# A change to a kernel

A Trainium2 kernel in Tile. Each change is traced through the code before it is run; then its result is given, and at the end why.

## The inputs

From the reference program:

~~~python
D_MODEL = 1024
BATCH = 1
SEQ = 512
DEPTH = 1
CHUNK = 64
HEAD_DIM = 64
N_BRANCH = 4
BRANCH_WIDTH = D_MODEL // N_BRANCH
CONV_WIDTH = 3
SC_WIDTH = BRANCH_WIDTH
SB_HEADS = BRANCH_WIDTH // HEAD_DIM
SB_WIDTH = SB_HEADS * HEAD_DIM
SB_BLOCK = 128
RW_HEADS = BRANCH_WIDTH // HEAD_DIM
RW_WIDTH = RW_HEADS * HEAD_DIM
RW_DECAY_LORA = 64
RW_A_LORA = 64
RW_GATE_LORA = 128
RW_GN_EPS = 64e-5
RW_DECAY_SCALE = math.exp(-0.5)
SG_GROUPS = 4
SG_WIDTH = BRANCH_WIDTH
SG_GROUP_WIDTH = SG_WIDTH // SG_GROUPS
SG_CHUNK = 128
D_FF = ((8 * D_MODEL // 3 + 127) // 128) * 128
RMS_EPS = 1e-6
LN_EPS = 1e-5
SC_OFF = 0
SB_OFF = SC_OFF + 3 * SC_WIDTH
RW_OFF = SB_OFF + 3 * SB_WIDTH
RW_COLS = 3 * RW_WIDTH + RW_DECAY_LORA + RW_A_LORA + RW_GATE_LORA
SG_OFF = RW_OFF + RW_COLS
GATE_OFF = SG_OFF + 2 * SG_WIDTH
IN_COLS = GATE_OFF + N_BRANCH * D_MODEL
kernel_name = "hybrid_gated_parallel_streaming_encoder"
~~~

The reference program's inputs, by name, type and shape:

~~~text
x: float32 [1, 512, 1024]
mix_norm_g: float32 [1, 1024]
w_in: float32 [1, 1024, 7168]
gate_b: float32 [1, 4096]
sc_conv_w: float32 [1, 3, 256]
sc_out: float32 [1, 256, 1024]
sb_out: float32 [1, 256, 1024]
rw_mu: float32 [1, 1024]
rw_w0: float32 [1, 256]
rw_w2: float32 [1, 64, 256]
rw_a0: float32 [1, 256]
rw_a2: float32 [1, 64, 256]
rw_g2: float32 [1, 128, 256]
rw_k_k: float32 [1, 256]
rw_k_a: float32 [1, 256]
rw_r_k: float32 [1, 4, 64]
rw_gn_g: float32 [1, 256]
rw_gn_b: float32 [1, 256]
rw_out: float32 [1, 256, 1024]
sg_ln_g: float32 [1, 256]
sg_ln_b: float32 [1, 256]
sg_w: float32 [1, 4, 128, 128]
sg_b: float32 [1, 4, 128]
sg_out: float32 [1, 256, 1024]
w_o: float32 [1, 1024, 1024]
ffn_norm_g: float32 [1, 1024]
w_up: float32 [1, 1024, 5632]
ffn_conv_w: float32 [1, 3, 5632]
w_down: float32 [1, 2816, 1024]
final_norm_g: float32 [1024]
~~~

## The kernel

This version passes the check below. Parts that the changes do not touch are left out, as marked.

~~~python
import math
from contextlib import ExitStack
import concourse.bass as bass
import concourse.tile as tile
from concourse import mybir
from concourse.masks import make_identity
from concourse._compat import with_exitstack
F32 = mybir.dt.float32
F32R = mybir.dt.float32r
AF = mybir.ActivationFunctionType
ALU = mybir.AluOpType
AX = mybir.AxisListType
P = 128
T = 512
D = 1024
NT = T // P
KT = D // P
DFF = 2816
FT = DFF // P
RMS_EPS = 1e-6
LN_EPS = 1e-5
GN_EPS = 64e-5
DECAY = math.exp(-0.5)
NEG = -1.0e30
NRA, NWA = 4, 7
NWB = 9
NACT = 8
YA, YB, YC, YD, YE, YF, YG, YH = 6, 16, 32, 20, 15, 5, 11, 3
Y1 = 3
YS = 2
WN = 19
WN2 = 5
ND = 3
FN = 4
NWARM = 12
WO = 10
LAST = ((0, 512), (512, 768), (768, 1024))
FC = 384
# ... lines 39 to 47 left out
):
    nc = tc.nc
    vec, act, pe, pool, sp = nc.vector, nc.scalar, nc.tensor, nc.gpsimd, nc.sync
    const = ctx.enter_context(tc.tile_pool(name="const", bufs=1))
    wA = ctx.enter_context(tc.tile_pool(name="wA", bufs=1))
    hpool = ctx.enter_context(tc.tile_pool(name="hpool", bufs=1))
    psum = ctx.enter_context(tc.tile_pool(name="psum", bufs=4, space=bass.MemoryType.PSUM))
    small = ctx.enter_context(tc.tile_pool(name="small", bufs=4))
    dram = ctx.enter_context(tc.tile_pool(name="dram", bufs=1, space=bass.MemoryType.DRAM))
    def open_pool(name, side="left"):
        st = ExitStack()
        p = st.enter_context(tc.tile_pool(name=name, bufs=1, side=side, reuse_waits="tile"))
        return p, st
    def bank(tag="mm"):
        return psum.tile([P, 512], F32, tag=tag, name=tag, bufs=4)
    npool, nst = open_pool("npool", "right")
    one = npool.tile([1, P], F32, name="one")
    vec.memset(one, 1.0)
    ones_f = npool.tile([P, P], F32, name="ones_f")
    vec.memset(ones_f, 1.0)
    g_row = npool.tile([KT, P], F32, name="g_row")
    eps = const.tile([P, 1], F32, name="eps")
# ... lines 70 to 72 left out
    def load_x(tt):
        xx = npool.tile([P, D], F32, tag="x0", name="x0", bufs=4)
        sp.dma_start(out=xx, in_=x[0, tt * P:(tt + 1) * P, :])
        x0.append(xx)
# ... lines 77 to 79 left out
    ident = const.tile([P, P], F32, name="ident")
    make_identity(nc, ident)
    def split(src, hi, lo, eng=vec):
        act.copy(hi, src)
        eng.tensor_tensor(out=lo, in0=src, in1=hi.bitcast(F32), op=ALU.subtract)
    wslots = [(wA, NRA, NWA)] * NWA
    n_piece = [0]
    def load_piece(k, parts):
        wp_, nr, nh = wslots[n_piece[0] % len(wslots)]
        n_piece[0] += 1
        raw = wp_.tile([P, 512], F32, tag="raw", name="raw", bufs=nr)
        hi = wp_.tile([P, 512], F32R, tag="whi", name="whi", bufs=nh)
        lo = wp_.tile([P, 512], F32R, tag="wlo", name="wlo", bufs=nh)
        rv = raw.rearrange("p (k c) -> p k c", k=k)
        for (sl, src) in parts:
            sp.dma_start(out=rv[:, :, sl], in_=src)
        return (raw, hi, lo), (hi.rearrange("p (k c) -> p k c", k=k), lo.rearrange("p (k c) -> p k c", k=k))
    def piece(k, parts):
        raw_hi_lo, hl = load_piece(k, parts)
        split(*raw_hi_lo)
        return hl
    def rows_of(w):
        return w.rearrange("(k p) c -> p k c", p=P)
    w_in_v = rows_of(w_in[0])
    w_up_v = rows_of(w_up[0])
    def col_unit(w, *cols, get=piece):
        n = 256 // len(cols)
        return [get(2, [(slice(n * i, n * i + n), w[:, 2 * h:2 * h + 2, c:c + n]) for i, c in enumerate(cols)]) for h in range(w.shape[1] // 2)]
    def row_unit(w, i):
        return [piece(1, [(slice(0, 512), w[:, i:i + 1, 512 * h:512 * h + 512])]) for h in range(2)]
    threads = {}
    def spawn(thread, gen):
        threads.setdefault(thread, []).append([gen, 0])
    def step(thread):
        while threads.get(thread):
            it = threads[thread][0]
            if it[1] > 0:
                it[1] -= 1
                return
            try:
                it[1] = (next(it[0]) or 1) - 1
                return
            except StopIteration:
                threads[thread].pop(0)
    def tick():
        for thread in list(threads):
            step(thread)
    def finish(thread, steps=None):
        while threads.get(thread) and steps != 0:
            threads[thread][0][1] = 0
            step(thread)
            steps = None if steps is None else steps - 1
    def mm3(ps, sh, sl, mh, ml, first, last):
        pe.matmul(ps, lhsT=sh, rhs=mh, start=first, stop=False)
        pe.matmul(ps, lhsT=sh, rhs=ml, start=False, stop=False)
        pe.matmul(ps, lhsT=sl, rhs=mh, start=False, stop=last)
        tick()
    hH = hpool.tile([P, KT, T], F32R, tag="hH", name="hH")
    hL = hpool.tile([P, KT, T], F32R, tag="hL", name="hL")
    def half_of(hf):
        return slice(512 * hf, 512 * hf + 512)
    def norm_sums(ss, xs, sq, hf):
        act.activation(out=sq[:, half_of(hf)], in_=xs[:, half_of(hf)], func=AF.Square, accum_out=ss[:, hf:hf + 1])
    def norm_factor(ss):
        s1 = small.tile([P, 1], F32, tag="s1", name="s1")
        vec.tensor_tensor(out=s1, in0=ss[:, 0:1], in1=ss[:, 1:2], op=ALU.add)
        rt = small.tile([P, 1], F32, tag="rt", name="rt")
        act.activation(out=rt, in_=s1, func=AF.Sqrt, scale=1.0 / D, bias=eps)
        rs = small.tile([P, 1], F32, tag="rs", name="rs")
        vec.reciprocal(out=rs, in_=rt)
        return rs
    def norm_start(np_, bufs=2):
        return (small.tile([P, 4], F32, tag="ss", name="ss"), np_.tile([P, D], F32, tag="sq", name="sq", bufs=1), np_.tile([P, D], F32, tag="xn", name="xn", bufs=bufs))
    def norm_to_h(np_, xs, gb, st, tt, early, wait=1, tag="mm"):
        ss, sq, xn = st
        rs = norm_factor(ss)
        if early:
            dg = np_.tile([P, P], F32, tag="diag", name="diag", bufs=2)
# ... lines 158 to 172 left out
    def gain(xn, xs, gb, hf):
        vec.tensor_tensor(out=xn[:, half_of(hf)], in0=xs[:, half_of(hf)], in1=gb[hf], op=ALU.mult)
# ... lines 175 to 179 left out
    gT_mix = npool.tile([P, KT, 1], F32, name="gT_mix")
    mix_rs, mix_pt = {}, {}
    def mix_stats(tt):
        ss, sq, _ = norm_start(npool)
        for hf in range(2):
            norm_sums(ss, x0[tt], sq, hf)
        mix_rs[tt] = norm_factor(ss)
    def mix_gain(tt, half):
        hf_ = npool.tile([P, 4, P], F32, tag="hf", name="hf", bufs=4)
        vec.tensor_tensor(out=hf_, in0=mix_pt[tt, half].rearrange("p (k t) -> p k t", k=4),
                          in1=gT_mix[:, half * 4:half * 4 + 4, :].broadcast_to([P, 4, P]), op=ALU.mult)
        return hf_, hH[:, half * 4:half * 4 + 4, tt * P:(tt + 1) * P], hL[:, half * 4:half * 4 + 4, tt * P:(tt + 1) * P]
# ... lines 192 to 200 left out
    stackA = npool.tile([P, P], F32, name="stackA")
    pool.memset(stackA, 0.0)
    r0 = 0
    def row_load(nm, src, n):
        nonlocal r0
        rows[nm] = r0
        sp.dma_start(out=stackA[r0:r0 + n, :], in_=src)
        r0 += n
# ... lines 209 to 222 left out
    stackB = npool.tile([P, P], F32, name="stackB")
    sp.dma_start(out=stackB, in_=fcw[0:P])
    with tc.manual_schedule(engines={mybir.EngineType.PE, mybir.EngineType.Activation, mybir.EngineType.DVE}):
        for tt in range(2):
            mix_stats(tt)
            dg = npool.tile([P, P], F32, tag="diag", name="diag", bufs=2)
# ... lines 229 to 242 left out
        split(*first[3][0], pool)
        vec.tensor_tensor(out=s0[2], in0=s0[0], in1=s0[1].bitcast(F32), op=ALU.subtract)
        split(*s1)
        s0, s1 = mix_gain(0, 1), mix_gain(1, 1)
        split(*s0)
        split(*s1)
        for tt in range(2, 4):
            mix_stats(tt)
            mix_xn[tt] = npool.tile([P, D], F32, tag="xn", name="xn", bufs=2)
            act.mul(mix_xn[tt], x0[tt], mix_rs[tt])
    def mix_rest():
        yield WN
        for tt in range(2, 4):
            for half in range(2):
                mix_pt[tt, half] = pt = bank("wk")
                for k in range(4):
                    ks = slice((half * 4 + k) * P, (half * 4 + k + 1) * P)
                    pe.transpose(out=pt[:, k * P:(k + 1) * P], in_=mix_xn[tt][:, ks], identity=ident)
                split(*mix_gain(tt, half))
            yield WN2
# ... lines 263 to 265 left out
    vecs = const.tile([P, 2 * P], F32, name="vecs")
    def col(nm, i):
        j = rows[nm] + i
        return vecs[:, j:j + 1]
    def ffc(k, i):
        r = k * 2 * FT + i
        return vecs[:, P + r:P + r + 1] if r < P else col("ffc", r - P)
    def turn_vectors():
        pv = bank("wk")
        pe.transpose(out=pv[:, 0:P], in_=stackA, identity=ident)
        pe.transpose(out=pv[:, P:2 * P], in_=stackB, identity=ident)
        vec.tensor_copy(vecs, pv[:, 0:2 * P])
        yield 2
    def gemm2(u):
        ps = [bank(), bank()]
        for ci, kt in [(ci, kt) for h in range(4) for ci in range(2) for kt in range(2 * h, 2 * h + 2)]:
            hi, lo = u[kt // 2]
            cs = slice(ci * P, (ci + 1) * P)
            mm3(ps[ci], hi[:, kt % 2, cs], lo[:, kt % 2, cs], hH[:, kt, :], hL[:, kt, :], kt == 0, kt == KT - 1)
        return ps
    def gemm2_halves(units, between):
        ps = [[bank(), bank()] for _ in units]
        for t2_ in range(2):
            t_ = slice(256 * t2_, 256 * t2_ + 256)
            for u, pu in zip(units, ps):
                for ci, kt in [(ci, kt) for h in range(4) for ci in range(2) for kt in range(2 * h, 2 * h + 2)]:
                    hi, lo = u[kt // 2]
                    cs = slice(ci * P, (ci + 1) * P)
                    mm3(pu[ci][:, t_], hi[:, kt % 2, cs], lo[:, kt % 2, cs], hH[:, kt, t_], hL[:, kt, t_], kt == 0, kt == KT - 1)
            if t2_ == 0:
                between()
        return ps
    ypool, yst = open_pool("ypool")
    yH, yL = {}, {}
    def y_split(br, j, src):
        tg, nb = {"a": ("yab", 2), "b": ("yab", 2), "c": ("yc", 2), "d": ("yd", 2)}[br]
        y = ypool.tile([P, 2, T], F32R, tag=tg, name="y", bufs=nb)
        yH[br, j], yL[br, j] = y[:, 0, :], y[:, 1, :]
        split(src, yH[br, j], yL[br, j])
    def mixed(ps, mi, nm, bufs=1):
        zs = rp.tile([P, T + 1], F32, tag="zs", name="zs", bufs=2)
        pool.memset(zs[:, 0:1], 0.0)
        act.copy(zs[:, 1:T + 1], ps)
        d = rp.tile([P, T], F32, tag="zd", name="zd")
        vec.tensor_tensor(out=d, in0=zs[:, 0:T], in1=zs[:, 1:T + 1], op=ALU.subtract)
        zm = rp.tile([P, T], F32, tag=nm, name=nm, bufs=bufs)
        vec.scalar_tensor_tensor(out=zm, in0=d, scalar=col("mu", mi), in1=zs[:, 1:T + 1], op0=ALU.mult, op1=ALU.add)
        return zm
    def c8(ap):
        return ap.rearrange("p (c t) -> p c t", t=64)
    def c42(ap):
        return ap.rearrange("p (q e t) -> p q e t", e=2, t=64)
    UB = [64, 0]
    AC = [0, 64]
    RC = [64, 0]
    scr = [dram.tile([8 * P, 16], F32, tag=f"scr{j}", name="scr") for j in range(2)]
    scr2 = [dram.tile([2, 8 * P, 16], F32, tag=f"scr2{j}", name="scr2") for j in range(2)]
    stage = [0]
    def rwkv_half(j, lora, xg, zk, zr, zv):
# ... lines 325 to 327 left out
        def t2(tag, nm=None, bufs=1):
            return (rt if tag in ("u0", "bo", "gT") else rp).tile([P, T], F32, tag=tag, name=nm or tag, bufs=bufs)
        def inst(tag, nm):
            return (rt if tag in ("u0", "abT") else rp).tile([P, 8, 64], F32, tag=tag, name=nm)
        def parts_of(src):
            qH = rp.tile([P, T], F32R, tag="tJ", name="qH")
            qL = rp.tile([P, T], F32R, tag="qL", name="qL")
            split(src, qH, qL)
            def head_sum(ps):
                for n, q_ in enumerate((qH, qL)):
                    pe.matmul(ps, lhsT=hones_r, rhs=q_, start=n == 0, stop=n == 1)
            return head_sum
# ... lines 340 to 350 left out
        vec.tensor_tensor_scan(out=cs, data0=scan_m.rearrange("p c t -> p (c t)"), data1=sg, initial=0.0, op0=ALU.mult, op1=ALU.add)
# ... lines 352 to 360 left out
        vec.tensor_scalar(out=ssm, in0=pss, scalar1=1e-24, scalar2=None, op0=ALU.max)
        wp = rp.tile([P, 8, 65], F32, tag="wp", name="wp", bufs=2)
# ... lines 363 to 369 left out
        k2 = t2("tK", "k2")
        vec.tensor_scalar(out=k2, in0=aa, scalar1=1.0, scalar2=col("k_a", j), op0=ALU.subtract, op1=ALU.mult)
        vec.scalar_tensor_tensor(out=k2, in0=k2, scalar=1.0, in1=zk, op0=ALU.add, op1=ALU.mult)
        rk = t2("tI", "rk")
        vec.scalar_tensor_tensor(out=rk, in0=zr, scalar=col("r_k", j), in1=k2, op0=ALU.mult, op1=ALU.mult)
# ... lines 375 to 379 left out
        vec.scalar_tensor_tensor(out=t1, in0=y0, scalar=-0.5, in1=ssm, op0=ALU.mult, op1=ALU.mult)
        vec.tensor_tensor(out=t1, in0=t1, in1=y0, op=ALU.mult)
        kkn = t2("tJ", "kkn")
        vec.scalar_tensor_tensor(out=kkn, in0=zk, scalar=col("k_k", j), in1=y0, op0=ALU.mult, op1=ALU.mult)
        vec.scalar_tensor_tensor(out=kkn, in0=t1, scalar=1.5, in1=kkn, op0=ALU.add, op1=ALU.mult)
        while j == 1 and stage[0] < 2:
            yield 1
        var = rp.tile([P, 4, 6, 64], F32, tag="var", name="var")
        act.copy(var[:, :, 0:6:5, :], c42(zv))
        w8 = wp.rearrange("p (q e) t -> p q e t", e=2)
        vec.tensor_tensor(out=var[:, :, 2:4, :], in0=c42(zr), in1=w8[:, :, :, 1:65], op=ALU.mult)
        vec.tensor_tensor(out=var[:, :, 1:5:3, :], in0=c42(kkn), in1=w8[:, :, :, 0:64], op=ALU.mult)
        kbt = rp.tile([P, 4, 4, 64], F32, tag="kbt", name="kbt")
        vec.tensor_tensor(out=kbt[:, :, 0:4:3, :], in0=c42(k2), in1=c42(wm), op=ALU.mult)
        vec.scalar_tensor_tensor(out=kkn, in0=kkn, scalar=-1.0, in1=aa, op0=ALU.mult, op1=ALU.mult)
        vec.tensor_tensor(out=kbt[:, :, 1:3, :], in0=c42(kkn), in1=c42(wm), op=ALU.mult)
        bo = t2("bo", bufs=2)
        vec.tensor_tensor(out=bo, in0=pb, in1=zv, op=ALU.mult)
        yield YB
        MT = rp.tile([P, 2, 2, 4, P], F32, tag="MT", name="MT")
        VAt = rp.tile([P, 8, 2, 64], F32, tag="VAt", name="VAt")
        KBx = rp.tile([P, 8, 2, 64], F32, tag="KBx", name="KBx")
        for hp in range(2):
# ... lines 403 to 412 left out
        dg = rp.tile([P, 8, 4, 16], F32, tag="tI", name="dg")
# ... lines 414 to 417 left out
        dc = rp.tile([P, 8, 16], F32, tag="dc", name="dc")
        vec.tensor_reduce(out=dc, in_=dg.rearrange("p i b c -> p i c b"), axis=AX.X, op=ALU.add)
# ... lines 420 to 433 left out
        ib = rp.tile([64, 4, 16, 16], F32, tag="kbt", name="ib")
# ... lines 435 to 444 left out
        Dc = rp.tile([P, 2, 8, 16], F32, tag="dc", name="Dc")
        for m in range(2):
            sp.dma_start(out=Dc[:, m], in_=scr2[j][m].rearrange("(i r) c -> r i c", i=8))
        Dm = rp.tile([P, 2, 8, 64], F32, tag="Dm", name="Dm")
# ... lines 449 to 452 left out
        def all_inst(fn):
            ps = bank("wk")
            for i in range(8):
                hp, q = divmod(i, 4)
                for e in range(2):
                    us = slice(UB[e], UB[e] + 64)
                    lt, rh = fn(i, hp, q, e, us)
                    pe.matmul(ps[us, i * 64:i * 64 + 64], lhsT=lt, rhs=rh, start=True, stop=True)
            return ps.rearrange("p (i c) -> p i c", i=8)
        def f_akv(i, hp, q, e, us):
            vs = slice(64 - us.start, P - us.start)
            return MT[vs, e, hp, q, AC[e]:AC[e] + 64], VAt[vs, 2 * q + e, hp, :]
# ... lines 465 to 471 left out
        vec.tensor_tensor(out=T32, in0=all_inst(lambda i, hp, q, e, us: (Dm[us, 1, i, :], P1[us, i, :])), in1=Dm[:, 0], op=ALU.add)
        TT = inst("tI", "TT")
        vec.tensor_tensor(out=TT, in0=all_inst(lambda i, hp, q, e, us: (P1[us, i, :], Dm[us, 1, i, :])), in1=Dm[:, 1], op=ALU.add)
        yield Y1
        P2 = rp.tile([P, 8, 32], F32, tag="P2", name="P2")
# ... lines 477 to 511 left out
        py = [bank("wk"), bank("wk")]
        def out_y(c, S):
            q, e = divmod(c, 2)
            for hp in range(2):
                ks = slice(64 * hp, 64 * hp + 64)
                oy = py[hp][64 * e:64 * e + 64, q * 64:q * 64 + 64]
                if c > 0:
                    pe.matmul(oy, lhsT=var[ks, q, 2 + e, :], rhs=S[ks, :], start=True, stop=False)
                pe.matmul(oy, lhsT=MT[:, e, hp, q, RC[e]:RC[e] + 64], rhs=VAt[:, c, hp, :], start=(c == 0), stop=True)
        for c in range(8):
# ... lines 522 to 526 left out
            else:
# ... lines 528 to 532 left out
                if c < 7:
                    Sw = rp.tile([P, 64], F32, tag="Sw", name="Sw", bufs=2)
                    vec.tensor_scalar(out=Sw, in0=S_prev, scalar1=wc, scalar2=None, op0=ALU.mult)
            yield YS
            if c < 7:
# ... lines 538 to 540 left out
                S_new = rp.tile([P, 64], F32, tag="S", name="S", bufs=3)
# ... lines 542 to 551 left out
        for hp in range(2):
            act.copy(Yt[:, hp:8:2, :], c8(py[hp])[:, 0:4, :])
        mean = small.tile([P, 8, 1], F32, tag="gmean", name="gmean")
        vec.tensor_reduce(out=mean, in_=Yt, axis=AX.X, op=ALU.add)
        vec.tensor_scalar(out=mean, in0=mean, scalar1=1.0 / 64, scalar2=None, op0=ALU.mult)
        vec.tensor_tensor(out=Yt, in0=Yt, in1=mean.broadcast_to([P, 8, 64]), op=ALU.subtract)
        ysq = inst("u0", "ysq")
        act.activation(out=ysq, in_=Yt, func=AF.Square)
        var_ = small.tile([P, 8, 1], F32, tag="gvar", name="gvar")
        vec.tensor_reduce(out=var_, in_=ysq, axis=AX.X, op=ALU.add)
        vec.tensor_scalar(out=var_, in0=var_, scalar1=1.0 / 64, scalar2=GN_EPS, op0=ALU.mult, op1=ALU.add)
        act.activation(out=var_, in_=var_, func=AF.Sqrt)
        rs = small.tile([P, 8, 1], F32, tag="grs", name="grs")
        vec.reciprocal(out=rs, in_=var_)
        vec.tensor_tensor(out=Yt, in0=Yt, in1=rs.broadcast_to([P, 8, 64]), op=ALU.mult)
        yield YD
        pt = bank("wk")
        for q in range(4):
            pe.transpose(out=pt[:, q * P:(q + 1) * P], in_=Yt[:, 2 * q:2 * q + 2, :].rearrange("p h n -> p (h n)"), identity=ident)
        yc = t2("u0", "yc")
        act.activation(out=yc, in_=pt, func=AF.Identity, scale=col("gn_g", j), bias=col("gn_b", j))
        vec.tensor_tensor(out=yc, in0=yc, in1=bo, op=ALU.add)
        vec.tensor_tensor(out=yc, in0=yc, in1=gT, op=ALU.mult)
        y_split("c", j, yc)
    pz, pz2 = gemm2_halves([u_first, u_second], lambda: (finish("norm"), spawn("norm", turn_vectors())))
    finish("norm")
    tri_f = npool.tile([P, P], F32, name="tri_f")
    pool.memset(tri_f, -1.0)
    pool.affine_select(out=tri_f, in_=tri_f, pattern=[[-1, P]], compare_op=ALU.is_ge, fill=0.0, base=0, channel_multiplier=1)
    neg_f = npool.tile([P, P], F32, name="neg_f")
    pool.memset(neg_f, NEG)
    pool.affine_select(out=neg_f, in_=neg_f, pattern=[[-1, P]], compare_op=ALU.is_ge, fill=0.0, base=0, channel_multiplier=1)
    tri_r = const.tile([P, P], F32R, name="tri_r")
    pool.tensor_copy(tri_r, tri_f)
    neg_r = const.tile([P, P], F32R, name="neg_r")
    pool.tensor_copy(neg_r, neg_f)
    mones_f = npool.tile([P, P], F32, name="mones_f")
    vec.memset(mones_f, -1.0)
    mones_r = const.tile([P, P], F32R, name="mones_r")
    vec.tensor_copy(mones_r, mones_f)
    ident_r = const.tile([P, P], F32R, name="ident_r")
    pool.tensor_copy(ident_r, ident)
    hones = npool.tile([P, P], F32, name="hones")
    vec.memset(hones, 0.0)
    vec.memset(hones[0:64, 0:64], 1.0)
    vec.memset(hones[64:P, 64:P], 1.0)
    hones_r = const.tile([P, P], F32R, name="hones_r")
    vec.tensor_copy(hones_r, hones)
    cmask = const.tile([P, 2, P], F32, name="cmask")
    pool.memset(cmask, 1.0)
    for hb in (0, 64):
        for par in (0, 1):
            ac, rc = (0, 64) if par == 0 else (64, 0)
            va = cmask[hb:hb + 64, par, ac:ac + 64]
            pool.affine_select(out=va, in_=va, pattern=[[1, 64]], compare_op=ALU.is_gt, fill=0.0, base=0, channel_multiplier=-1)
            vr = cmask[hb:hb + 64, par, rc:rc + 64]
            pool.affine_select(out=vr, in_=vr, pattern=[[1, 64]], compare_op=ALU.is_ge, fill=0.0, base=0, channel_multiplier=-1)
    omask = const.tile([P, 64], F32, name="omask")
    pool.memset(omask, 0.0)
    for b in range(4):
        v = omask[32 * b:32 * b + 32, 32 * (b % 2) + 16:32 * (b % 2) + 32]
        pool.memset(v, 1.0)
        pool.affine_select(out=v, in_=v, pattern=[[0, 16]], compare_op=ALU.is_gt, fill=0.0, base=16, channel_multiplier=-1)
    dmask = const.tile([P, 64], F32, name="dmask")
    pool.memset(dmask, 1.0)
    for b in range(2):
        v = dmask[64 * b:64 * b + 64, :].rearrange("p (b c) -> p b c", b=4)
        pool.affine_select(out=v, in_=v, pattern=[[-16, 4], [0, 16]], compare_op=ALU.is_ge, fill=0.0, base=0, channel_multiplier=1)
        pool.affine_select(out=v, in_=v, pattern=[[16, 4], [0, 16]], compare_op=ALU.is_ge, fill=0.0, base=15, channel_multiplier=-1)
    scan_m = const.tile([P, 8, 64], F32, name="scan_m")
    pool.memset(scan_m, 1.0)
    pool.memset(scan_m[:, :, 0:1], 0.0)
    nst.close()
    rt, rtst = open_pool("rt", "right")
    rp, rst = open_pool("rp", "right")
    w2a2 = rp.tile([P, 256], F32, name="w2a2")
    act.dma_start(out=w2a2[0:64, :], in_=rw_w2[0])
    act.dma_start(out=w2a2[64:P, :], in_=rw_a2[0])
    g2 = rp.tile([P, 256], F32, name="g2")
    act.dma_start(out=g2, in_=rw_g2[0])
    lora, xg = mixed(pz[0], 6, "lora"), mixed(pz[1], 7, "xg")
    act.activation(out=lora[0:64, :], in_=lora[0:64, :], func=AF.Tanh)
    act.activation(out=xg, in_=xg, func=AF.Sigmoid)
    zk0, zr0 = mixed(pz2[0], 2, "zk"), mixed(pz2[1], 0, "zr")
    pz = gemm2(col_unit(w_in_v, RW0 + 512))
    zv0, zv1 = mixed(pz[0], 4, "zv", 2), mixed(pz[1], 5, "zv", 2)
    spawn("rw", rwkv_half(0, lora, xg, zk0, zr0, zv0))
    tmp, tst = open_pool("tmp")
    pss2 = gemm2(col_unit(w_in_v, SC0))
    bg = []
    for j in range(2):
        ps = pss2[j]
        b_ = tmp.tile([P, T], F32, tag="scb", name="scb", bufs=2)
        act.copy(b_, ps)
        bg.append(b_)
    pss2 = gemm2(col_unit(w_in_v, SC0 + 256))
    cg = []
    for j in range(2):
        ps = pss2[j]
        c_ = tmp.tile([P, T], F32, tag="scc", name="scc", bufs=2)
        act.copy(c_, ps)
        cg.append(c_)
    pss2 = gemm2(col_unit(w_in_v, SC0 + 512))
    for j in range(2):
        ps = pss2[j]
        cx = tmp.tile([P, T], F32, tag="scx", name="scx", bufs=2)
        vec.tensor_tensor(out=cx, in0=ps, in1=cg[j], op=ALU.mult)
        ca = cg[j]
        act.activation(out=ca, in_=cx, func=AF.Copy, scale=col("sc", 4 + j))
        vec.scalar_tensor_tensor(out=ca[:, 1:T], in0=cx[:, 0:T - 1], scalar=col("sc", 2 + j), in1=ca[:, 1:T], op0=ALU.mult, op1=ALU.add)
        vec.scalar_tensor_tensor(out=ca[:, 2:T], in0=cx[:, 0:T - 2], scalar=col("sc", j), in1=ca[:, 2:T], op0=ALU.mult, op1=ALU.add)
        vec.tensor_tensor(out=ca, in0=ca, in1=bg[j], op=ALU.mult)
        y_split("a", j, ca)
    tst.close()
    gp, gst = open_pool("gp")
    lngb = gp.tile([P, 2, 256], F32, name="lngb")
    sp.dma_start(out=lngb[:, 0, :], in_=sg_ln_g.broadcast_to([P, 256]))
    sp.dma_start(out=lngb[:, 1, :], in_=sg_ln_b.broadcast_to([P, 256]))
    ws = gp.tile([P, 4, P], F32, name="ws")
    pool.dma_start(out=ws, in_=sg_w[0].rearrange("g t s -> t g s"))
    pool.affine_select(out=ws, in_=ws, pattern=[[0, 4], [-1, P]], compare_op=ALU.is_ge, fill=0.0, base=0, channel_multiplier=1)
    wsT = gp.tile([P, 4, P], F32, name="wsT")
    psg = [bank() for _ in range(NT)]
    for kt in range(KT):
        hi, lo = piece(1, [(slice(0, 512), w_in_v[:, kt:kt + 1, SG0:SG0 + 512])])
        for tt in range(NT):
            t_ = slice(tt * P, (tt + 1) * P)
            mm3(psg[tt], hH[:, kt, t_], hL[:, kt, t_], hi[:, 0, :], lo[:, 0, :], kt == 0, kt == KT - 1)
    uv = gp.tile([P, NT, 512], F32, name="uv")
    mv = gp.tile([P, NT, 2], F32, name="mv")
    for tt in range(NT):
        ps = psg[tt]
        act.activation(out=uv[:, tt, :], in_=ps, func=AF.Gelu_apprx_tanh)
        st = small.tile([P, 6], F32, tag="bst", name="bst")
        vec.bn_stats(out=st, in_=uv[:, tt, 256:512])
        vec.bn_aggr(out=mv[:, tt, :], in_=st)
    def sg_tail():
        pt = bank("wk")
        for g in range(4):
            pe.transpose(out=pt[:, g * P:(g + 1) * P], in_=ws[:, g, :], identity=ident)
        vec.tensor_copy(wsT, pt.rearrange("p (g t) -> p g t", g=4))
        rstd = gp.tile([P, NT, 1], F32, name="lrstd")
        vec.tensor_scalar(out=rstd, in0=mv[:, :, 1:2], scalar1=LN_EPS, scalar2=None, op0=ALU.add)
        act.activation(out=rstd, in_=rstd, func=AF.Sqrt)
        rst2 = gp.tile([P, NT, 1], F32, name="lrst2")
        vec.reciprocal(out=rst2, in_=rstd)
        for tt in range(NT):
            vn = uv[:, tt, 256:512]
            vec.tensor_scalar(out=vn, in0=vn, scalar1=mv[:, tt, 0:1], scalar2=rst2[:, tt, :], op0=ALU.subtract, op1=ALU.mult)
            vec.tensor_tensor(out=vn, in0=vn, in1=lngb[:, 0, :], op=ALU.mult)
            vec.tensor_tensor(out=vn, in0=vn, in1=lngb[:, 1, :], op=ALU.add)
        yield YG
        for g in range(4):
            pm = bank("wk")
            gs = slice(64 * g, 64 * g + 64)
            pe.matmul(pm[:, 0:256], lhsT=wsT[:, g, :], rhs=uv[:, :, 256 + 64 * g:320 + 64 * g], start=True, stop=True)
            vec.scalar_tensor_tensor(out=uv[:, :, gs], in0=pm[:, 0:256].rearrange("p (n c) -> p n c", n=4), scalar=col("sg_b", g),
                                     in1=uv[:, :, gs], op0=ALU.add, op1=ALU.mult)
        yield YH
        for j in range(2):
            pt = bank("wk")
            for tt in range(NT):
                pe.transpose(out=pt[:, tt * P:(tt + 1) * P], in_=uv[:, tt, j * P:(j + 1) * P], identity=ident)
            y_split("d", j, pt)
    spawn("sg", sg_tail())
    step("sg")
    pz = gemm2(col_unit(w_in_v, RW0 + 256 + P, RW0 + P))
    zk1, zr1 = mixed(pz[0], 3, "zk"), mixed(pz[1], 1, "zr")
    spawn("rw1", rwkv_half(1, lora, xg, zk1, zr1, zv1))
    finish("sg")
    gst.close()
    mpool, mst = open_pool("mpool")
    mg = mpool.tile([P, KT, T], F32, name="mg")
    outs = {"a": sc_out, "b": sb_out, "c": rw_out, "d": sg_out}
    def gates(br, first, last, dds=range(4)):
        bi = "abcd".index(br)
        for dd in dds:
            ug = col_unit(w_in_v, GATE0 + bi * D + dd * 256)
            (uo,) = col_unit(rows_of(outs[br][0]), dd * 256)
            pgate = gemm2(ug)
            for ci in range(2):
                d = 2 * dd + ci
                gt = mpool.tile([P, T], F32, tag="gate", name="gate", bufs=2)
                act.activation(out=gt, in_=pgate[ci], func=AF.Sigmoid, bias=col("gate_b", bi * 8 + d))
                pb = bank()
                for k in range(2):
                    cs = slice(ci * P, (ci + 1) * P)
                    mm3(pb, uo[0][:, k, cs], uo[1][:, k, cs], yH[br, k], yL[br, k], k == 0, k == 1)
                if first:
                    vec.tensor_tensor(out=mg[:, d, :], in0=pb, in1=gt, op=ALU.mult)
                else:
                    vec.tensor_tensor(out=gt, in0=pb, in1=gt, op=ALU.mult)
                    vec.tensor_tensor(out=mg[:, d, :], in0=mg[:, d, :], in1=gt, op=ALU.add)
                if last:
                    split(mg[:, d, :], mgH[:, d, :], mgL[:, d, :])
    gates("a", True, False)
    gates("d", False, False, range(ND))
    finish("rw")
    while stage[0] < 4:
        finish("rw1", 1)
    rst.close()
    apool, ast = open_pool("apool", "right")
    HS = [slice(0, 64), slice(64, P)]
    qS, qL, kS, vS = [], [], [], []
    def lo_of(out, src, hi):
        vec.tensor_tensor(out=out, in0=src, in1=hi.bitcast(F32), op=ALU.subtract)
    pss2 = gemm2(col_unit(w_in_v, SB0))
    for j in range(2):
        ps = pss2[j]
        qs = apool.tile([P, 2, T], F32R, tag="qS", name="qS", bufs=2)
        ql = apool.tile([P, T], F32R, tag="qL", name="qL", bufs=2)
        for hp in range(2):
            own, oth = HS[hp], HS[1 - hp]
            act.mul(qs[own, hp, :], ps[own, :], 0.125)
            act.mul(qs[oth, hp, :], ps[own, :], 0.125)
            vec.scalar_tensor_tensor(out=ql[own, :], in0=ps[own, :], scalar=0.125, in1=qs[own, hp, :].bitcast(F32), op0=ALU.mult, op1=ALU.subtract)
        qS.append(qs)
        qL.append(ql)
    pss2 = gemm2(col_unit(w_in_v, SB0 + 256))
    for j in range(2):
        ps = pss2[j]
        ks = apool.tile([P, 2, T], F32R, tag="kS", name="kS", bufs=2)
        for hp in range(2):
            own, oth = HS[hp], HS[1 - hp]
            act.copy(ks[own, hp, :], ps[own, :])
            lo_of(ks[oth, hp, :], ps[own, :], ks[own, hp, :])
        kS.append(ks)
    pss2 = gemm2(col_unit(w_in_v, SB0 + 512))
    for j in range(2):
        ps = pss2[j]
        v = apool.tile([P, T], F32, tag="vT", name="vT", bufs=2)
        act.copy(v, ps)
        pt = bank("wk")
        for s in range(4):
            pe.transpose(out=pt[:, s * P:(s + 1) * P], in_=v[:, s * P:(s + 1) * P], identity=ident)
        vs = apool.tile([P, 2, NT, P], F32R, tag="vS", name="vS", bufs=2)
        for hp in range(2):
            own, oth = HS[hp], HS[1 - hp]
            src = pt.rearrange("p (s c) -> p s c", s=4)[:, :, own]
            act.copy(vs[:, hp, :, own], src)
            lo_of(vs[:, hp, :, oth], src, vs[:, hp, :, own])
        vS.append(vs)
    OFF = [0, 512, 1024, 896]
    W = [512, 384, 256, 128]
    def attention():
        for j in range(2):
            yt = apool.tile([P, T], F32, tag="yt", name="yt", bufs=2)
            for hp in range(2):
                own, oth = HS[hp], HS[1 - hp]
                zb = [bank("wk"), bank("wk"), bank("wk")]
                def zreg(si, t0=0):
                    b, o = divmod(OFF[si], 512)
                    return zb[b][:, o + t0:o + W[si]]
                for si in range(4):
                    pe.matmul(zreg(si), lhsT=kS[j][:, hp, si * P:(si + 1) * P], rhs=qS[j][:, hp, si * P:T], start=(si != 3), stop=False)
                    pe.matmul(zreg(si), lhsT=kS[j][own, hp, si * P:(si + 1) * P], rhs=qL[j][own, si * P:T], start=False, stop=False)
                    pe.matmul(zreg(si)[:, 0:P], lhsT=ident_r, rhs=neg_r, start=False, stop=(si != 1))
                yield Y1
                az = apool.tile([P, 1280], F32, tag="az", name="az", bufs=2)
                spH = apool.tile([P, 1280], F32R, tag="spH", name="spH", bufs=2)
                spL = apool.tile([P, 1280], F32R, tag="spL", name="spL", bufs=2)
                BR = [(0, 512, 512), (512, 1024, 512), (1024, 1280, 256)]
                for b, (a, e, w) in enumerate(BR):
                    act.activation(out=az[:, a:e], in_=zb[b][:, 0:w], func=AF.Abs)
                act.activation(out=az, in_=az, func=AF.Exp, scale=-1.0)
                act.activation(out=az, in_=az, func=AF.Ln, bias=1.0)
                for b, (a, e, w) in enumerate(BR):
                    vec.scalar_tensor_tensor(out=az[:, a:e], in0=zb[b][:, 0:w], scalar=0.0, in1=az[:, a:e], op0=ALU.max, op1=ALU.add)
                split(az, spH, spL)
                yield YE
                for si in range(4):
                    for sj in range(si, 4):
                        lt = tri_r if sj == si else mones_r
                        reg = zreg(si, (sj - si) * P)
                        for n, s_ in enumerate((spH, spL)):
                            pe.matmul(reg, lhsT=lt, rhs=s_[:, OFF[sj]:OFF[sj] + W[sj]], start=False, stop=(sj == 3 and n == 1), skip_group_check=True)
                aH = apool.tile([P, 1280], F32R, tag="spH", name="aH", bufs=2)
                aL = apool.tile([P, 1280], F32R, tag="spL", name="aL", bufs=2)
                for b, (a, e, w) in enumerate(BR):
                    act.activation(out=az[:, a:e], in_=zb[b][:, 0:w], func=AF.Exp)
                for a, e in ((0, 512), (512, 1280)):
                    split(az[:, a:e], aH[:, a:e], aL[:, a:e])
                yield YF
                po = bank("wk")
                for si in range(4):
                    cols = slice(OFF[si], OFF[si] + W[si])
                    for n, a_ in enumerate((aH, aL)):
                        pe.matmul(po[:, si * P:T], lhsT=vS[j][:, hp, si, :], rhs=a_[:, cols], start=(si == 0 and n == 0), stop=(si == 3 and n == 1))
                act.copy(yt[own, :], po[oth, :])
                vec.tensor_tensor(out=yt[own, :], in0=po[own, :], in1=yt[own, :], op=ALU.add)
            y_split("b", j, yt)
    spawn("rw", attention())
    gates("d", False, False, range(ND, 4))
    finish("rw1")
    gates("c", False, False)
    finish("rw")
    ast.close()
    rtst.close()
    fpool, fst = open_pool("fpool", "right")
    xt = fpool.tile([P, NT, D], F32, name="xt")
    mhl, mhst = open_pool("mhl", "right")
    mgH = mhl.tile([P, KT, T], F32R, name="mgH")
    mgL = mhl.tile([P, KT, T], F32R, name="mgL")
    gates("b", False, True)
    def tok_gemm(sh, sl, nk, units, first_nk, finish, last=None):
        banks = {}
        def go(tt, kt, hfs, cols=slice(0, 512)):
            if tt not in banks:
                banks[tt] = [bank("mm" if tt % 2 == 0 else "wk") for _ in range(2)]
            t_ = slice(tt * P, (tt + 1) * P)
            for hf in hfs:
                hi, lo = units[kt][hf]
                mm3(banks[tt][hf][:, cols], sh(kt)[:, t_], sl(kt)[:, t_], hi[:, 0, cols], lo[:, 0, cols], kt == 0, kt == nk - 1)
        for kt in range(first_nk):
            for tt in range(NT):
                go(tt, kt, (0, 1))
        for tt in range(NT):
            if last and tt == NT - 1:
                for n, (a, e) in enumerate(LAST):
                    hf, cols = a // 512, slice(a % 512, (e - 1) % 512 + 1)
                    if n == 0:
                        banks[tt] = [bank("wk"), bank("wk")]
                    elif n > 1:
                        banks[tt][hf] = bank("mm")
                    for kt in range(nk):
                        go(tt, kt, (hf,), cols)
                    last(tt, n, a, e, banks[tt][hf][:, cols])
                break
            for hfs in ((0, 1),) if tt < NT - 1 else ((0,), (1,)):
                for kt in range(first_nk, nk):
                    go(tt, kt, hfs)
                for hf in hfs:
                    finish(tt, hf, banks[tt][hf])
    mst.close()
    yst.close()
    wB, wst = open_pool("wB")
    wslots[:] = [(wA, NRA, NWA)] * NWA + [(wB, 2, NWB)] * NWB
    n_piece[0] = 0
    gb_ffn = fpool.tile([P, D], F32, tag="gb", name="gb_ffn")
    act.dma_start(out=gb_ffn, in_=ffn_norm_g.broadcast_to([P, D]))
    for tt in range(NT):
        sp.dma_start(out=xt[:, tt, :], in_=x[0, tt * P:(tt + 1) * P, :])
    def add_x(tt, hf, bk):
        vec.tensor_tensor(out=xt[:, tt, half_of(hf)], in0=xt[:, tt, half_of(hf)], in1=bk, op=ALU.add)
    uo = [row_unit(rows_of(w_o[0]), i) for i in range(KT)]
    sts = {}
    def fin_o(tt, hf, bk):
        add_x(tt, hf, bk)
        if hf == 0:
            sts[tt] = norm_start(fpool)
        norm_sums(sts[tt][0], xt[:, tt, :], sts[tt][1], hf)
        gb = [gb_ffn[:, half_of(i)] for i in range(2)]
        if tt == NT - 1:
            gain(sts[tt][2], xt[:, tt, :], gb, hf)
        if hf == 1:
            spawn("norm", norm_to_h(fpool, xt[:, tt, :], gb, sts[tt], tt, tt == NT - 1, WO))
            step("norm")
    hH = hpool.tile([P, KT, T], F32R, tag="hH", name="h2H")
    hL = hpool.tile([P, KT, T], F32R, tag="hL", name="h2L")
    tok_gemm(lambda kt: mgH[:, kt, :], lambda kt: mgL[:, kt, :], KT, uo, FN, fin_o)
    mhst.close()
    gb_fin = fpool.tile([P, D], F32, tag="gb", name="gb_fin")
    act.dma_start(out=gb_fin, in_=final_norm_g.rearrange("(o c) -> o c", o=1).broadcast_to([P, D]))
    fp, fpst = open_pool("fp")
    aH, aL = {}, {}
    def conv(ps, i, tag):
        t0 = fp.tile([P, T], F32, tag=tag, name=tag, bufs=2)
        act.activation(out=t0, in_=ps, func=AF.Copy, scale=ffc(2, i))
        vec.scalar_tensor_tensor(out=t0[:, 1:T], in0=ps[:, 0:T - 1], scalar=ffc(1, i), in1=t0[:, 1:T], op0=ALU.mult, op1=ALU.add)
        vec.scalar_tensor_tensor(out=t0[:, 2:T], in0=ps[:, 0:T - 2], scalar=ffc(0, i), in1=t0[:, 2:T], op0=ALU.mult, op1=ALU.add)
        return t0
    def up_pair(i):
        u = col_unit(w_up_v, i * P, DFF + i * P)
        pu = gemm2_halves([u], lambda: finish("norm"))[0] if i == 0 else gemm2(u)
        ga = conv(pu[0], i, "ga")
        act.activation(out=ga, in_=ga, func=AF.Silu)
        va = conv(pu[1], FT + i, "va")
        vec.tensor_tensor(out=va, in0=va, in1=ga, op=ALU.mult)
        aH[i] = fp.tile([P, T], F32R, tag="aH", name="aH", bufs=NACT)
        aL[i] = fp.tile([P, T], F32R, tag="aL", name="aL", bufs=NACT)
        split(va, aH[i], aL[i])
    def fin_last(tt, n, a, e, bk):
        parts = LAST if tt == NT - 1 else ((0, 512), (512, D))
        cols = slice(a, e)
        vec.tensor_tensor(out=xt[:, tt, cols], in0=xt[:, tt, cols], in1=bk, op=ALU.add)
        if n == 0:
            sts[tt] = norm_start(fpool) + (small.tile([P, 1], F32, tag="part", name="part"),)
        ss, sq, xn, part = sts[tt]
        act.activation(out=sq[:, cols], in_=xt[:, tt, cols], func=AF.Square, accum_out=ss[:, n:n + 1])
        vec.tensor_tensor(out=xn[:, cols], in0=xt[:, tt, cols], in1=gb_fin[:, cols], op=ALU.mult)
        if n == 0:
            vec.tensor_scalar(out=part, in0=ss[:, 0:1], scalar1=1.0 / D, scalar2=RMS_EPS, op0=ALU.mult, op1=ALU.add)
        elif n < len(parts) - 1:
            vec.scalar_tensor_tensor(out=part, in0=ss[:, n:n + 1], scalar=1.0 / D, in1=part, op0=ALU.mult, op1=ALU.add)
        else:
            rt_ = small.tile([P, 1], F32, tag="rt", name="rt")
            act.activation(out=rt_, in_=ss[:, n:n + 1], func=AF.Sqrt, scale=1.0 / D, bias=part)
            rs = small.tile([P, 1], F32, tag="rs", name="rs")
            vec.reciprocal(out=rs, in_=rt_)
            vec.tensor_scalar(out=xn[:, 0:FC], in0=xn[:, 0:FC], scalar1=rs, scalar2=None, op0=ALU.mult)
            sp.dma_start(out=out[0, tt * P:(tt + 1) * P, 0:FC], in_=xn[:, 0:FC])
            act.mul(xn[:, FC:D], xn[:, FC:D], rs)
            sp.dma_start(out=out[0, tt * P:(tt + 1) * P, FC:D], in_=xn[:, FC:D])
    def fin_half(tt, hf, bk):
        fin_last(tt, hf, 512 * hf, 512 * hf + 512, bk)
    GROUPS = [(0, 6), (6, 12), (12, 18), (18, 22)]
    for a, e in GROUPS:
        for i in range(a, e):
            up_pair(i)
        ud = [row_unit(rows_of(w_down[0]), i) for i in range(a, e)]
        tok_gemm(lambda kt: aH[a + kt], lambda kt: aL[a + kt], e - a, ud, 0, *((fin_half, fin_last) if e == FT else (add_x,)))
    fpst.close()
    wst.close()
    fst.close()
_INS = ["x", "mix_norm_g", "w_in", "gate_b", "sc_conv_w", "sc_out", "sb_out", "rw_mu", "rw_w0", "rw_w2",
        "rw_a0", "rw_a2", "rw_g2", "rw_k_k", "rw_k_a", "rw_r_k", "rw_gn_g", "rw_gn_b", "rw_out", "sg_ln_g",
        "sg_ln_b", "sg_w", "sg_b", "sg_out", "w_o", "ffn_norm_g", "w_up", "ffn_conv_w", "w_down", "final_norm_g"]
_OUTS = [((1, 512, 1024), "float32")]
def kernel(**inputs):
    import numpy as _np
    import concourse.bacc as _bacc
    import concourse.tile as _tile
    from concourse import mybir as _mybir
    from concourse.bass_utils import run_bass_kernel_spmd as _run
    nc = _bacc.Bacc("TRN2", target_bir_lowering=False, num_devices=1)
    arrays, args = {}, []
    for name in _INS:
        a = _np.ascontiguousarray(inputs[name])
        arrays[f"in_{name}_dram"] = a
        args.append(nc.dram_tensor(f"in_{name}_dram", a.shape, _mybir.dt.from_np(a.dtype), kind="ExternalInput").ap())
    for i, (shape, dtype) in enumerate(_OUTS):
        dt = _mybir.dt.from_np(_np.dtype(dtype))
        args.append(nc.dram_tensor(f"out_{i}_dram", shape, dt, kind="ExternalOutput").ap())
    with _tile.TileContext(nc) as tc:
        hybrid_encoder_layer(tc, *args)
    r = _run(nc, [arrays], core_ids=[0])
    got = tuple(r.results[0][f"out_{i}_dram"] for i in range(len(_OUTS)))
    return got[0]
~~~

## The check

Each version is built for the chip and then run in the instruction-level simulator with its race detector on. The run must end, and the outputs must be finite and agree with the reference within bounds. A version can fail by a data race, a semaphore race, a deadlock, NaN or inf, wrong values, a read of memory that it has not written, or a refusal by the build. The simulator fills memory that was never written with NaN and refuses most reads of bytes that still belong to an earlier tile. Tile gives a tile its slot at its first write; tiles of one tag take their slots in the order in which the code first writes them, while other ready work may be reordered; a deadlock over slots is found when the kernel is built. The race detector takes semaphore waits and drains, with what follows from them, as order. Queue order serves between TensorE's matmuls and transposes, except in the row-tile case below; on another engine it does not order a compute instruction's write after an earlier compute instruction's read, whatever the distance. It also counts as data races, when nothing orders them, two engines on one PSUM bank and 32-partition quadrant, reads included; two matmuls from different row tiles of one tiling mode into one bank and quadrant; and two Pool instructions in which different Q7 cores both read or both write the same 16 partitions, the cores being counted from each operand's start partition. A wait on an engine's compute instruction covers its earlier compute instructions. Most reads of SBUF or PSUM bytes last written under another tensor's name are refused, padding included.

## Change 1, to the kernel above

~~~diff
--- before.py
+++ after.py
@@ -759,12 +759,12 @@
     for j in range(2):
         ps = pss2[j]
         qs = apool.tile([P, 2, T], F32R, tag="qS", name="qS", bufs=2)
-        ql = apool.tile([P, T], F32R, tag="qL", name="qL", bufs=2)
+        ql = apool.tile([P, 2, T], F32R, tag="qL", name="qL", bufs=2)
         for hp in range(2):
-            own, oth = HS[hp], HS[1 - hp]
-            act.mul(qs[own, hp, :], ps[own, :], 0.125)
-            act.mul(qs[oth, hp, :], ps[own, :], 0.125)
-            vec.scalar_tensor_tensor(out=ql[own, :], in0=ps[own, :], scalar=0.125, in1=qs[own, hp, :].bitcast(F32), op0=ALU.mult, op1=ALU.subtract)
+            own = HS[hp]
+            for to in (own, HS[1 - hp]):
+                act.mul(qs[to, hp, :], ps[own, :], 0.125)
+                vec.scalar_tensor_tensor(out=ql[to, hp, :], in0=ps[own, :], scalar=0.125, in1=qs[own, hp, :].bitcast(F32), op0=ALU.mult, op1=ALU.subtract)
         qS.append(qs)
         qL.append(ql)
     pss2 = gemm2(col_unit(w_in_v, SB0 + 256))
@@ -804,7 +804,7 @@
                     return zb[b][:, o + t0:o + W[si]]
                 for si in range(4):
                     pe.matmul(zreg(si), lhsT=kS[j][:, hp, si * P:(si + 1) * P], rhs=qS[j][:, hp, si * P:T], start=(si != 3), stop=False)
-                    pe.matmul(zreg(si), lhsT=kS[j][own, hp, si * P:(si + 1) * P], rhs=qL[j][own, si * P:T], start=False, stop=False)
+                    pe.matmul(zreg(si), lhsT=kS[j][:, hp, si * P:(si + 1) * P], rhs=qL[j][:, hp, si * P:T], start=False, stop=False)
                     pe.matmul(zreg(si)[:, 0:P], lhsT=ident_r, rhs=neg_r, start=False, stop=(si != 1))
                 yield Y1
                 az = apool.tile([P, 1280], F32, tag="az", name="az", bufs=2)
~~~

### Trace

1. The hunks.
- Tile `ql`, tag `qL` in `apool`, 2 slots: shape goes from `[P, T]` to `[P, 2, T]`, so 2048 becomes 4096 bytes per partition per slot.
- The `hp` loop: `oth` is replaced by a loop over `to`; per `hp` there are two ScalarE writes of `qs` and now two VectorE writes of `ql[to, hp, :]`.
- `attention`: the second score matmul takes all 128 partitions of `kS[j][:, hp, ...]` and `qL[j][:, hp, ...]`, in place of the 64 rows `own`.

2. Is `ql` fully written before it is read? For hp=0, `to` is 0:64, then 64:128, both in plane 0. For hp=1, `to` is 64:128, then 0:64, both in plane 1. Four blocks of 64 x 512 cover the tile under its own name, for j=0 and j=1. With two tiles and two slots, neither slot is reused while `attention` reads it.

3. Does each `ql` write read a finished input? `in1=qs[own, hp, :]` is written on the first pass, where `to` equals `own`. The second pass reads the same block while `act.mul` writes the other half. For hp=1, own is 64:128 of plane 1, again written first. No later line overwrites it. Tile records the ScalarE-to-VectorE dependency and emits the wait.

4. Is the new VectorE instruction legal with inputs on `own` and output on `oth`? It has one PSUM tensor input and one SBUF tensor input, with an fp32 immediate, so the limit of one PSUM tensor is kept. The VectorE hang condition needs two SBUF tensor inputs in different quadrants; here there is one. Inputs on one half and output on the other is also the form of `lo_of(ks[oth, hp, :], ps[own, :], ks[own, hp, :])`, with the same operand kinds. The output is F32R, 512 elements, in SBUF.

5. Can ScalarE and VectorE collide on `ps`? Both now read one bank in the same quadrants, alternating: mul, subtract, mul, subtract. The Trainium skill's PSUM page says such read pairs collide. Tile serializes any two engines on one bank within a tensor, so the new reader is ordered against both muls. The slot's release depends on all accessors, including the added read, so the `mm` bank is not refilled early.

6. What does the wider matmul compute? For hp=0, `ks` rows 0:64 hold the high part of k and rows 64:128 its low part. `ql` plane 0 holds the low part of q in both halves. The sum is khi·qlo + klo·qlo. The first matmul gives khi·qhi + klo·qhi. Together they make (khi+klo)(qhi+qlo); the added term is tiny and belongs to the exact product. For hp=1 the halves swap in both operands, so rows still pair by head dimension. The other head does not enter, since `ks[oth, hp]` derives from `ps[own]`.

7. Shapes and flags. si=0: lhsT `[128, 128]`, rhs `[128, 512]`. si=1: rhs 128:512, 384 columns. si=2: 256 columns in bank 2. si=3: rhs 384:512, 128 columns at bank 1 offset 384, with its first matmul unflagged after si=1 cleared the bank. The changed matmul keeps `start=False, stop=False`, so the clears are unchanged. It now uses the full array rather than a 64-row tile, hence adds no row-tile pairing in the bank.

8. Space. `apool` per partition: qS, qL, kS, vS 4 x 8192 = 32768; vT and yt 8192; az, spH, spL 30720; total 71680, up 4096. Beneath it: wA 36864, hpool 32768, mpool 20480, ypool 24576, printed const tiles about 7712, small about 1152 and rt at most 12288 by the printed tags, making 135840. The sum is 207520 against about 208 KiB, leaving about 5,300.

9. That margin is modest and some tile lines are left out, so a second bound helps. `rp` occupied the same place above `rt`, also beside `mpool`, and its printed tags already reach about 66888 bytes; `aa`, `wm`, `y0`, `t1`, `ssm` and `P1` are allocated in left-out lines. The total is not exact, but nothing printed exceeds the limit.

10. Does a cycle over slots arise? No tag gains an allocation and PSUM allocations keep their order, so the added instructions add only forward dependencies.

11. Weighing: no fault found. The riskiest new access is the matmul's read of `ql` rows `oth`, closed by the loop `for to in (own, HS[1 - hp])`, which writes them. SBUF space is the remaining doubt. The forecast is a pass, with slightly finer scores.

Verdict before the run: it passes the check (chance of passing: 91 in 100).

### Result

The version passed the check. It also gave the right result on a Trainium2 chip.

## Why change 1 passed

A near version read memory that it had not written, or went out of bounds:

~~~text
RuntimeError: Attempt to read data for sbuf tensor qS_2985 (id: 463) accessed memory that's potentially conflicting with
  - zs_1583 (line 306, id: 254)
  - zd_1586 (line 309, id: 255)
~~~

From that version to this one:

~~~diff
--- before.py
+++ after.py
@@ -763,5 +763,5 @@
         for hp in range(2):
             own = HS[hp]
-            for to in HS:
+            for to in (own, HS[1 - hp]):
                 act.mul(qs[to, hp, :], ps[own, :], 0.125)
                 vec.scalar_tensor_tensor(out=ql[to, hp, :], in0=ps[own, :], scalar=0.125, in1=qs[own, hp, :].bitcast(F32), op0=ALU.mult, op1=ALU.subtract)
~~~

The fragile point is the VectorE subtraction inside the new loop. Whatever `to` is, it reads `in1=qs[own, hp, :]`, while the `act.mul` just before it writes only `qs[to, hp, :]`. The first trip must therefore have `to` equal to `own`, and `for to in (own, HS[1 - hp]):` ensures this for both heads.

The near version wrote `for to in HS:`. For hp=0 the order is the same. For hp=1, `own` is partitions 64:128 but the first `to` is 0:64, so the subtraction reads plane 1, rows 64:128 of `qs` before anything has written them. `apool` opens on the right side after `rst.close()`, so those bytes still belong to `rp` tiles. The message says exactly that: a read of `qS_2985` conflicts with `zs_1583` and `zd_1586`. It does not name the reading instruction; this subtraction is likely the one.

The deciding rule, from the check and the message, is that for most reads a tile's bytes must be written under its own name before they are read. Tile orders recorded accesses and cannot supply a write that the code issues only later.

The widened matmul is also sound: the loop fills both halves of each `ql` plane, and `kS` holds high and low parts of one head, so the extra product is klo·qlo, part of the exact score.

The trace in hindsight. The forecast was right. Step 3 decided it: for hp=1 the first pass writes 64:128 of plane 1, the block both subtractions read. Step 2 covers the four `ql` blocks and step 6 the added product. Recounted: `apool` 71680 bytes, the sum 207520, the margin about 5,300, and the printed `rp` tags about 66888. Steps 8 and 9 rested partly on left-out tile lines; the successful build settles the space doubt, and the chip run gave the right result. Step 11 ranks the matmul's read of `ql` as riskiest, whereas the near version's fault was the read of `qs` that step 3 had closed.

To carry over. When copies of a derived tile are written in a loop over partition halves and each trip reads one fixed half of a source tile filled in the same loop, run the first trip for every head and check that this half is written first.
